# A change to a kernel

A Trainium2 kernel in raw Bass. Each change is traced through the code before it is run; then its result is given, and at the end why.

## The inputs

From the reference program:

~~~python
D_MODEL = 1024
BATCH = 1
SEQ = 256
DEPTH = 2
MEM_LEN = 256
HEAD_DIM = 64
SELF_WIDTH = 3 * D_MODEL // 4
N_MOBA_HEADS = SELF_WIDTH // HEAD_DIM
N_DIFF_HEADS = SELF_WIDTH // (2 * HEAD_DIM)
N_MEM_HEADS = 4
MEM_WIDTH = N_MEM_HEADS * HEAD_DIM
A_IN = 3 * SELF_WIDTH + MEM_WIDTH
B_IN = SELF_WIDTH + MEM_WIDTH
D_FF = 4 * D_MODEL
MOBA_BLOCK = 256
MOBA_TOPK = 3
Q_BLOCK = 128
MOBA_Q_CHUNK = 32
ROPE_THETA = 10000.0
EPS = 1e-6
NEG = -1e30
N_A_LAYERS = DEPTH // 2
N_B_LAYERS = DEPTH - N_A_LAYERS
N_HEADS = 16
HEAD_DIM_2 = D_MODEL // N_HEADS
D_FF_2 = ((8 * D_MODEL // 3 + 127) // 128) * 128
CONV_WIDTH = 3
CHUNK = 64
N_A_LAYERS_2 = DEPTH // 2
N_B_LAYERS_2 = DEPTH - N_A_LAYERS_2
RMS_EPS = 1e-6
FORGET_BIAS = 3.0
_drawn_inputs = setup_inputs
def setup_inputs(seed=0):
    out = dict(first_inputs(seed))
    for name, value in second_inputs(seed + 1).items():
        if name != "x":
            out[name + "_2"] = value
    return out
def setup_inputs(seed=0):
    import zlib
    import numpy as np
    out = dict(_drawn_inputs(seed))
    spreads = {}
    factors = {'a_lambda': 4.633,
     'a_subln': 2.685,
     'a_mem_norm': 8.0,
     'kv_norm': 6.894,
     'b_norm_attn': 8.0,
     'b_mem_norm': 8.0,
     'b_norm_mlp': 3.401,
     'fox_pre_g_2': 2.785}
    for name, (base, spread) in spreads.items():
        noise = np.random.default_rng([zlib.crc32(name.encode()), seed]).standard_normal(out[name].shape)
        drawn = base * np.exp(spread * noise) if base else spread * noise
        out[name] = __import__('jax').numpy.asarray(drawn.astype(out[name].dtype))
    for name, factor in factors.items():
        out[name] = (out[name] * factor).astype(out[name].dtype)
    return out
~~~

## The kernel

This version passes the check below. Parts that the changes do not touch are left out, as marked.

~~~python
import math
from contextlib import ExitStack
import numpy as np
import concourse.bass as bass
from concourse import mybir
P = 128
D = 1024
TOK = 256
KT = D // P
HEAD = 64
SELF_W = 3 * D // 4
MEM_W = D - SELF_W
# ... lines 13 to 75 left out
def build_program(nc, ins, out):
# ... lines 77 to 82 left out
    with ctx:
        def sb(name, shape, dt=f32):
            return ctx.enter_context(nc.sbuf_tensor(name, shape, dt))
        def sem(name):
            return ctx.enter_context(nc.semaphore(name))
# ... lines 88 to 96 left out
        H = sb("H", [P, KT, TOK])
# ... lines 98 to 125 left out
        rstd = sb("rstd", [P, TOK])
# ... lines 127 to 131 left out
        with ExitStack() as mlp:
            def mlp_sb(name, shape, dt=f32):
                return mlp.enter_context(nc.sbuf_tensor(name, shape, dt))
            a_hi = mlp_sb("a_hi", [P, D_FF // P, TOK], f32r)
            a_lo = mlp_sb("a_lo", [P, D_FF // P, TOK], f32r)
            c_buf2 = mlp_sb("conv_buf", [P, 4, TOK])
# ... lines 138 to 144 left out
        u_buf = H[:, 0:4, :]
        m_buf = H[:, 4:6, :]
# ... lines 147 to 164 left out
        bank = [ctx.enter_context(nc.psum_tensor(f"bank{b}", [P, 2 * TOK], f32)) for b in range(8)]
# ... lines 166 to 179 left out
        tile_out = sem("tile_out")
# ... lines 181 to 213 left out
        tap1_ready = sem("tap1_ready")
        m_ready = sem("m_ready")
# ... lines 216 to 226 left out
        sub_lo = sem("sub_lo")
        wf_in = sem("wf_in")
        wf_split = sem("wf_split")
        f_logits = sem("f_logits")
        f_abs = sem("f_abs")
        f_log = sem("f_log")
        f_cum = sem("f_cum")
        f_saved = sem("f_saved")
        f_row_in = [sem(f"f_row_in{b}") for b in range(2)]
        f_ready = sem("f_ready")
        out_done = sem("out_done")
        xr_done = sem("xr_done")
        xr_out = sem("xr_out")
        gain_in = sem("gain_in")
        gain_squared = sem("gain_squared")
        gain_joined = sem("gain_joined")
        y_half = sem("y_half")
        y_squared = sem("y_squared")
        y_first_ready = sem("y_first_ready")
        y_rstd = sem("y_rstd")
        x_new = sem("x_new")
        x_squared = sem("x_squared")
        x_mean_ready = sem("x_mean_ready")
        xt_done = sem("xt_done")
        block = ctx.enter_context(nc.Block())
        OPERANDS = {"mem_a": (0, 1), "in_a": (8, 1), "mem_b": (16, 1), "up_a": (24, 1), "in_b": (32, 2),
                    "q_b": (33, 2), "up_b": (48, 1), "in_sb": (56, 1), "up_sb": (64, 1), "in_fox": (72, 2),
                    "q_fox": (73, 2), "up_fox": (88, 1)}
        GAIN_OF = {"mem_a": "a_mem_norm", "mem_b": "b_mem_norm", "in_a": "a_norm_attn", "up_a": "a_norm_mlp",
                   "q_b": "b_norm_attn", "in_b": "kv_norm", "up_b": "b_norm_mlp", "in_sb": "joint",
                   "up_sb": "ffn_pre_g_2.0", "in_fox": "kv_norm_g_2", "q_fox": "fox_pre_g_2",
                   "up_fox": "ffn_pre_g_2.1"}
        NORMS = {n: i for i, n in enumerate(
            ["in_a", "mem_a", "up_a", "in_b", "up_b", "in_sb", "final", "up_sb",
             "in_fox", "up_fox"])}
        MS_AFTER = {"in_a": 3, "up_a": 1, "in_b": 2, "up_b": 1, "in_sb": 3, "up_sb": 1, "in_fox": 3,
                    "up_fox": 1}
        UNROLLED = ("down_b",)
        TOGETHER = ("up_sb", "up_fox")
        TOKEN_NORMS = ("up_sb", "in_fox", "up_fox")
        TOKEN_STAGES = list(TOKEN_K)
        CHUNK = 2 * P
        VALUE_PIECES = 4
        ROPE_PAIRS = SELF_W // P
        SUMMED = len(heads["stick"]) - 4
        LAST_TILE = {name: plan[name]["tiles"] - plan[name]["values"] - 1 for name in ("in_b", "in_sb")}
        joint_gain, joint_root = lam_in[:, 0, 0:KT], lam_in[:, 1, 0:KT]
        joint_eps = lam_in[:, 2, 0:1]
        def gain(name, k):
            if name == "joint":
                return joint_gain[:, bass.ds(k, 1)]
            return gains[:, GAINS.index(name), bass.ds(k, 1)]
        def operand_count(name, i, per, k):
            first, step = OPERANDS[name]
            return i * (per * step) + (first + step * k + 1)
        PRODUCTS = {"up_a": 0, "up_b": D_FF // P, "up_sb": 2 * D_FF // P, "up_fox": 2 * D_FF // P + D_FF2 // P}
        DOWN_OF = {"down_a": "up_a", "down_b": "up_b"}
        FIRST_TAP = {"up_sb": 0, "up_fox": 2 * D_FF2 // P}
        OUT_BANK = (0, 1, 4, 5)
        FIRST = slice(0, KT * P // 2)
        SQUARED = {name: {(0, 0): 1, (1, 0): 2 if name.startswith("out") else 3,
                          (0, 1): 3 if name.startswith("out") else 2, (1, 1): 4} for name in TOKEN_K}
        X_NEW = ((1, 2, 3, 6), (4, 5, 7, 8))
        MEMORY_K, LAST_K = (SELF_W // P, SELF_W // P + 1), SELF_W // P - 1
        TOKEN_BANK = {(0, 0): 0, (0, 1): 1, (1, 0): 4, (1, 1): 5}
        def token_out(name, group, tt):
            ends = [s for s, (of, _) in enumerate(token_units(name)) if of == group][-1]
            if tt == 0:
                return y_half, 2 * TOKEN_STAGES.index(name) + group + 1
            return units_done, plan[name]["unit"] + ends + 1
        def transposed_x(k):
            return bank[(3, 6, 4, 2)[k % 4]][:, k // 4 * TOK:(k // 4 + 1) * TOK]
        by_n = {u["n"]: u for units in heads.values() for u in units}
        DIFF_TILES = 6
        CONSTS = [(ident, "ident"), (rope_c, "rope_c"), (rope_s, "rope_s"),
                  (mask_in, "mask_in"), (mask_ex, "mask_ex"), (subln, "subln"),
                  (conv, "conv"), (lam_in, "lam"), (b_f, "b_f")]
        def in_turns(x):
            return x.rearrange("p (h a) -> p a h", h=2)
        def halves_of(x):
# ... lines 307 to 312 stand in the diff
        def output_feature_tile(u):
            return u["j"] + (SELF_W // P if u["mem"] else 0)
        def attention_units(name):
            return [u for kind in FUSED[name] for u in heads[kind]]
        def pair_of(name):
            units = attention_units(name)
            def pair(p):
                return units[2 * p:2 * p + 2] if 0 <= p < len(units) // 2 else []
            return pair
        def transposed_bank(u):
            return bank[6] if u["diff"] or u["half"] == 0 else bank[2]
        by_tile = {u["tile"]: u for u in by_n.values()}
        def left_bank(tile):
            u = by_tile[tile]
            return (sub_out, u["j"] + 1) if u["diff"] else (o_out, u["plain"] + 1)
        def values_before(name):
            return VALUE_PIECES * list(FUSED).index(name)
        def fused_tiles(name):
            return plan[name]["tiles"] - plan[name]["values"] + (plan["mem_b"]["tiles"] if name == "in_a" else 0)
        def fused(name, tile, step, lags, tail={}):
            tiles, pairs = fused_tiles(name), len(attention_units(name)) // 2
            between, behind = step
            for s in range(LAG[name] + pairs + lags):
                if 2 * s < tiles:
                    tile(2 * s)
                if (s, 0) in tail:
                    tail[s, 0]()
                between(s - LAG[name])
                if 2 * s + 1 < tiles:
                    tile(2 * s + 1)
                if (s, 1) in tail:
                    tail[s, 1]()
                behind(s - LAG[name])
                if (s, 2) in tail:
                    tail[s, 2]()
        @block.sync
        def _(sp):
            sp.dma_start(gains[:], ins["gains"]).then_inc(gains_in, 16)
            halves = [slice(h * KT // 2, (h + 1) * KT // 2) for h in range(2)]
            def opening():
                w = ins["w_mem_a"]
                sp.dma_start(raw[:, 0, FIRST], w[0, :, FIRST]).then_inc(first_in, 16)
                sp.dma_start(ZM[:, halves[0], :], ins["mem"][:, halves[0], :]).then_inc(mem_in[0], 16)
                sp.dma_start(raw[:, 0, FIRST.stop:], w[0, :, FIRST.stop:]).then_inc(raw_in[0], 16)
                sp.dma_start(ZM[:, halves[1], :], ins["mem"][:, halves[1], :]).then_inc(mem_in[1], 16)
                for u in range(1, RING):
                    sp.dma_start(raw[:, u, 0:KT * P], w[u, :, :]).then_inc(raw_in[u], 16)
                for h in range(2):
                    sp.dma_start(X[:, halves[h], :], ins["x"][:, halves[h], :]).then_inc(x_in[h], 16)
                sp.dma_start(ones[:], ins["ones"]).then_inc(ones_in, 16)
            def load(g, f, part, free, slot):
                at, k = sum(g["ks"][:part]), g["ks"][part]
                sp.wait_ge(lo_ready, free)
                sp.dma_start(raw[:, slot, 0:k * P],
                             ins["w_" + g["name"]][f, :, at * P:(at + k) * P]).then_inc(raw_in[slot], 16)
            def rotate(name, j):
                pair = ROPE_PAIRS * list(FUSED).index(name) + j
                sp.wait_ge(tile_out, plan[name]["tile"] + 2 * j + 4)
                if pair >= 2:
                    sp.wait_ge(roped, pair - 1)
                at = 2 * (pair % 2)
                for piece in range(4):
                    src, dst = 32 * (piece ^ 1), 32 * piece
                    sp.dma_start(ROT[dst:dst + 32, at:at + 2, :],
                                 Z[src:src + 32, 2 + 2 * j:4 + 2 * j, :]).then_inc(rot_in[pair % 2], 16)
            def forget_rows(j):
                if j == 0:
                    sp.wait_ge(x_new, 2 * KT)
                    sp.wait_ge(f_saved, 16)
                if j >= 2:
                    sp.wait_ge(s_out, heads["forget"][2 * j - 3]["n"] + 1)
                at = 2 * (j % 2)
                sp.dma_start(forget_buf[:, at:at + 2, 0:TOK],
                             f_rows[2 * j:2 * j + 2, :].partition_broadcast(P)).then_inc(f_row_in[j % 2], 16)
            forget_at = {plan["in_fox"]["unit"] + 15 + 2 * j: j for j in range(HEADS2 // 2)}
            rotations = {}
            for name in ("in_a", "in_b"):
                for j in range(ROPE_PAIRS):
                    rotations[plan[name]["unit"] + plan[name]["values"] + 3 + 2 * j + 2 * RING - 2] = (name, j)
            for name in order:
# ... lines 393 to 437 left out
        def _(pe):
            n_ms, n_vt = [0], [0]
            def values(name):
# ... lines 441 to 446 left out
                for s, (group, _, width, k_tiles) in enumerate(value_units(name)):
# ... lines 448 to 453 left out
                    for at, k in enumerate(k_tiles):
# ... lines 455 to 460 left out
                        for tt in range(2):
                            dst, tokens = bank[2 * group + tt][:, 0:width], slice(tt * P, (tt + 1) * P)
                            if ahead and tt == 1:
                                nc.tensor.matmul(bank[0][:, 0:width], h1_lo[:, k, 0:P], in_turns(w_hi[:, slot, w]),
# ... lines 465 to 470 left out
                        for tt in range(1 if ahead else 0, 2):
                            dst, tokens = bank[2 * group + tt][:, 0:width], slice(tt * P, (tt + 1) * P)
# ... lines 473 to 507 left out
            def residual_half(half):
# ... lines 509 to 511 left out
                for tt in range(2):
                    for kk in range(4):
                        last = nc.tensor.transpose(bank[4 + tt][:, kk * P:(kk + 1) * P],
                                                   X[:, 4 * half + kk, tt * P:(tt + 1) * P], ident[:])
                last.then_inc(xr_done, 1)
            def query_key_tile(name, s, src_hi, src_lo):
# ... lines 518 to 524 left out
                for k in range(KT):
                    w = slice(k * P, (k + 1) * P)
                    dst, slot = bank[s % 2][:, 0:TOK], unit % RING
# ... lines 528 to 531 left out
            def token_gemm(name, src_hi, src_lo, operand_tile, start=0, stop=None):
                g = plan[name]
                units = token_units(name)
                def products(s, tt):
                    group, k0 = units[s]
                    slot, tokens = (g["unit"] + s) % RING, slice(tt * P, (tt + 1) * P)
                    for k in (k0, k0 + 1):
                        w = slice((k - k0) * TOKEN_WIDTH, (k - k0 + 1) * TOKEN_WIDTH)
                        dst = bank[TOKEN_BANK[group, tt]][:, 0:TOKEN_WIDTH]
# ... lines 541 to 545 left out
                for s, (group, k0) in list(enumerate(units))[start:stop]:
# ... lines 547 to 570 left out
                    for k, tt in sorted(passes, key=lambda at: at[1]) if ends else passes:
                        w, tokens = slice((k - k0) * TOKEN_WIDTH, (k - k0 + 1) * TOKEN_WIDTH), slice(tt * P, (tt + 1) * P)
                        dst = bank[TOKEN_BANK[group, tt]][:, 0:TOKEN_WIDTH]
# ... lines 574 to 580 left out
            def out_part(name, s, k_tiles):
                g = plan[name]
                slot, dst = (g["unit"] + s) % RING, bank[OUT_BANK[s]][:, 0:TOK]
# ... lines 584 to 597 left out
            def out_tiles(name, parts):
# ... lines 599 to 601 left out
                for s in range(RING, g["tiles"]):
                    slot, dst = (g["unit"] + s) % RING, bank[OUT_BANK[s % RING]][:, 0:TOK]
# ... lines 604 to 611 left out
            def gemm(name, src_hi, src_lo, operand_tile=None):
# ... lines 613 to 615 left out
                def trip(i, first=False, done=0):
                    for s in range(done, body * nk):
# ... lines 618 to 627 left out
                        for k in range(k_tiles):
                            w = slice(k * P, (k + 1) * P)
                            begin, end = part == 0 and k == 0, part == nk - 1 and k == k_tiles - 1
                            dst = bank[b][:, 0:TOK]
# ... lines 632 to 644 left out
                def together():
                    units = MS_AFTER[name] + 1
                    first_rows(name)
                    for k in range(KT):
                        pe.wait_ge(h_hi, operand_count(name, 0, 0, k))
                        w = slice(k * P, (k + 1) * P)
                        for s in range(units):
# ... lines 652 to 654 left out
                            dst, slot = bank[s][:, 0:TOK], (g["unit"] + s) % RING
# ... lines 656 to 658 left out
                        for s in range(units):
                            dst, slot = bank[s][:, 0:TOK], (g["unit"] + s) % RING
# ... lines 661 to 678 left out
            def mean_square(columns=False):
                norm = list(NORMS)[n_ms[0]]
                if norm in TOKEN_NORMS:
                    pe.wait_ge(x_mean_ready, TOKEN_NORMS.index(norm) + 1)
                    pe.wait_ge(rstd_ready, n_ms[0])
                    for tt in range(2):
                        last = nc.tensor.matmul(bank[7][:, tt * P:(tt + 1) * P],
# ... lines 686 to 696 left out
                last = nc.tensor.matmul(bank[7][:, 0:TOK], ones[:, 0:P], src[:], start=True, stop=True)
                for tt in range(2 if columns else 0):
                    last = nc.tensor.matmul(bank[7][:, TOK + tt:TOK + tt + 1], sumsq[:, tt * P:(tt + 1) * P],
# ... lines 700 to 702 left out
            def final_mean_square():
                nc.tensor.matmul(bank[6][:, 0:TOK], ones[:, 0:P], rstd_mem[:], start=True, stop=True).then_inc(ms_done, 1)
                n_ms[0] += 1
            def keep_warm(src, count, at=6):
                for _ in range(count):
                    nc.tensor.matmul(bank[at][:, 0:TOK], src[:, 0:P], src[:], start=True, stop=True)
            def transpose_values(src, first, tiles):
                for j in range(first, first + tiles, 2):
                    if n_vt[0]:
                        pe.wait_ge(vt_out, n_vt[0])
                    for tt in range(2):
                        for jj in range(2):
                            last = nc.tensor.transpose(bank[6][:, tt * TOK + jj * P:tt * TOK + (jj + 1) * P],
# ... lines 716 to 718 left out
            def attention(name):
# ... lines 720 to 731 left out
                def scores(two):
# ... lines 733 to 739 left out
                    for qt in range(2):
                        width = w0 if qt == 0 else TOK
                        for u in two:
                            rows = slice(HEAD * u["half"], HEAD * (u["half"] + 1))
                            dst = bank[4 + u["half"]][:, qt * w0:qt * w0 + width]
# ... lines 745 to 763 left out
                def outputs(two):
# ... lines 765 to 769 left out
                    dst = bank[(7, 3)[two[1]["tile"] % 2]]
# ... lines 771 to 782 left out
                def sub_square(u):
# ... lines 784 to 787 left out
                    nc.tensor.matmul(bank[2][:, j % 2 * TOK:(j % 2 + 1) * TOK], ones[:, 0:P], square[:, j % 2, :],
# ... lines 789 to 856 left out
            for k in range(KT):
                dst = bank[6][:, 0:TOK]
# ... lines 859 to 870 left out
        def run_projection(eng, name, lead, split, before=None, after=None, middle=None, opening=()):
# ... lines 872 to 921 left out
        def _(act):
# ... lines 923 to 936 left out
            def high(name, src, dst, i, per, k):
                nc.scalar.activation(dst[:, i * per + k, :], src[:, i * per + k, :], ACT.Identity,
# ... lines 939 to 970 left out
            def token_stage(name, entry=()):
                g, t = plan[name], TOKEN_STAGES.index(name)
                units = token_units(name)
                junk = square[:].rearrange("p b c -> p (b c)")
                def output_squared(group, tt):
                    act.wait_ge(*token_out(name, group, tt))
                    if SQUARED[name][group, tt] > 1:
                        act.wait_ge(y_squared, 4 * t + SQUARED[name][group, tt] - 1)
                    elif t:
                        act.wait_ge(x_squared, 4 * t)
                    nc.scalar.activation(junk, bank[TOKEN_BANK[group, tt]][:, 0:TOKEN_WIDTH], ACT.Square,
                                         scale=D ** -0.5,
                                         accum_out=y_part[:, group, tt:tt + 1]).then_inc(y_squared, 1)
                def output_scale(tt):
                    act.wait_ge(y_first_ready, 2 * t + tt + 1)
                    act.wait_ge(y_squared, 4 * t + SQUARED[name][1, tt])
                    link(nc.scalar.activation(y_log[:, tt:tt + 1], y_part[:, 1, tt:tt + 1], ACT.Ln,
                                              bias=y_first[:, tt:tt + 1]))
                    nc.scalar.activation(y_scale[:, tt:tt + 1], y_log[:, tt:tt + 1], ACT.Exp,
                                         scale=-0.5).then_inc(y_rstd, 1)
                for s, (group, k0) in enumerate(units):
                    ends = k0 == TOKEN_K[name] - 2
                    mixed, last_norm = name.startswith("out"), t == len(TOKEN_STAGES) - 1
                    if s == len(units) - 1:
                        for tt in range(2):
                            if mixed:
                                output_squared(0, tt)
                            output_squared(1, tt)
                            output_scale(tt)
                            if tt == 0 and not mixed and not last_norm:
                                split(0, RING, g["unit"] + s + RING - 1, KT)
                    elif ends and not mixed:
                        for tt in range(2):
                            output_squared(0, tt)
                    if g["unit"] + s + RING < total_units and s < len(units) - 2:
                        split(0, RING, g["unit"] + s + RING, KT)
                    if s in entry:
                        entry[s]()
            def new_operands(t, operands):
                junk = square[:].rearrange("p b c -> p (b c)")
                for k in range(KT):
                    act.wait_ge(xt_done, KT * t + k + 1)
                    for operand, dst in operands:
                        nc.scalar.activation(dst[:, k, :], transposed_x(k), ACT.Identity,
                                             scale=gain(GAIN_OF[operand], k)).then_inc(h_hi, 1)
                    if k == 1:
                        first = plan[operands[0][0]]["unit"]
                        split(0, RING, first + (RING - 2 if operands[0][0].startswith("up") else RING - 1), KT)
                    if k % 4 == 3:
                        half = k // 4
                        act.wait_ge(x_new, KT * t + X_NEW[1][2 * half + 1])
                        for tt in range(2):
                            act.wait_ge(*((x_squared, 4 * t + 2 * half + tt) if half or tt else (y_squared, 4 * t + 4)))
                            nc.scalar.activation(junk, x_tok[:, tt, half * TOKEN_WIDTH:(half + 1) * TOKEN_WIDTH],
                                                 ACT.Square, scale=D ** -0.5,
                                                 accum_out=x_part[:, half, tt:tt + 1]).then_inc(x_squared, 1)
                if operands[0][0].startswith("up"):
                    split(0, RING, plan[operands[0][0]]["unit"] + RING - 1, KT)
            def out_projection(name, operand):
                g = plan[name]
                for s in range(g["tiles"]):
                    if s < RING:
                        split(0, RING, g["unit"] + s + RING, KT)
                    act.wait_ge(tile_out, g["tile"] + s + 1)
                    high(operand, X, h2_hi, 0, 0, s)
                    squared(operand, X[:, s, :], 0, 0, s)
                    if s >= RING:
                        split(0, RING, g["unit"] + s + RING, KT)
            def relu(name):
                base, first_tile = PRODUCTS[name], plan[name]["tile"]
                def tile(i, done, b, first):
                    act.wait_ge(tile_out, i * 4 + (first_tile + b + 1))
                    nc.scalar.activation(a_hi[:, i * 4 + b, :], u_buf[:, b, :], ACT.Square).then_inc(a_hi_ready, 1)
                return tile
            def conv_high(name, i, b):
                pair = b // 2 - 1
                act.wait_ge(prod_ready, i * 2 + (PRODUCTS[name] + pair + 1))
                nc.scalar.copy(a_hi[:, i * 2 + pair, :], prod[:, pair % 2, :]).then_inc(a_hi_ready, 1)
            def conv_gelu(name):
                base, tap0, first_tile = PRODUCTS[name], FIRST_TAP[name], plan[name]["tile"]
                layer = 0 if name == "up_sb" else 1
                def tile(i, done, b, first):
# ... lines 1053 to 1064 stand in the diff
                        nc.scalar.activation(gate[:, pair, :], c_buf2[:, b - 1, :],
                                             ACT.Gelu_apprx_tanh).then_inc(gelu_ready, 1)
                        if not (first and b == 1):
                            conv_high(name, i, b - 1)
                return tile
            def project(name, before=None, after=None, middle=None):
                run_projection(act, name, RING, split, before, after, middle,
                               [("middle", 0), ("split", 0), ("middle", 1), ("after", 0), ("split", 1),
                                ("after", 1)])
            def norm_scale(columns=False):
                act.wait_ge(ms_done, n_norm[0] + 1)
                token = list(NORMS)[n_norm[0]] in TOKEN_NORMS
                scale = 1.0 if token else 1.0 / D
                eps = joint_eps if n_norm[0] == NORMS["in_sb"] else eps_col[:]
                dst = rstd_mem if n_norm[0] in (NORMS["mem_a"], NORMS["final"]) else rstd
                src = bank[6 if n_norm[0] == NORMS["final"] else 7][:, 0:TOK]
                if columns:
                    act.wait_ge(v_out, VALUE_PIECES * n_columns[0])
                    n_columns[0] += 1
                    link(nc.scalar.activation(log_ms_col[:], x_mean if token else bank[7][:, TOK:TOK + 2], ACT.Ln,
                                              scale=scale, bias=eps))
                    nc.scalar.activation(rstd_col[:], log_ms_col[:], ACT.Exp, scale=-0.5).then_inc(col_ready, 1)
                if n_norm[0] == NORMS["final"]:
                    act.wait_ge(rstd_ready, n_norm[0])
                link(nc.scalar.activation(log_ms[:], src, ACT.Ln, scale=scale, bias=eps))
                nc.scalar.activation(dst[:], log_ms[:], ACT.Exp, scale=-0.5).then_inc(rstd_ready, 1)
                n_norm[0] += 1
            def load_gelu():
                nc.scalar.preload_act_table(ACT.Gelu_apprx_tanh)
            def load_exp():
                nc.scalar.preload_act_table_set("natural_log_exp_and_others")
            def load_gate():
                act.wait_ge(prod_ready, PRODUCTS["up_b"] + D_FF // P)
                nc.scalar.dma_start(H[:, 0:KT // 2, :].rearrange("p a (b c) -> p (a b) c", c=P),
                                    ins["w_f"]).then_inc(wf_in, 16)
            def gate_high():
                act.wait_ge(wf_in, 16)
                nc.scalar.copy(wf_hi[:],
                               H[:, 0:KT // 2, :].rearrange("p a (b c) -> p (a b) c", c=P)).then_inc(wf_split, 1)
            def memory_operand(s):
                for k in range(4 * s, 4 * s + 4):
                    high("mem_b", ZM, h2_hi, 0, 0, k)
            def memory_squares(first):
                for k in (first, first + 1):
                    squared("mem_a", ZM[:, k, :], 0, 0, k)
            def values(name, middle=None):
                g = plan[name]
                units = value_units(name)
                for s, (group, first, width, k_tiles) in enumerate(units):
                    split(0, RING, g["unit"] + s + RING, KT)
                    if s == MS_AFTER[name]:
                        norm_scale(columns=True)
                    if name == "in_sb" and s == MS_AFTER[name]:
                        norm_scale()
                    if name == "in_a" and s < 2:
                        memory_operand(s)
                    if name == "in_a" and s in (2, 4, 5):
                        memory_squares((0, None, 4, 6)[s - 2])
                    if name == "in_sb" and s == 7:
                        residual_half(0)
                    if k_tiles.stop == KT:
                        act.wait_ge(units_done, g["unit"] + s + 1)
                        act.wait_ge(col_ready, n_columns[0])
                        for tt in range(2):
                            nc.scalar.activation(v_tok[:, tt, first:first + width],
                                                 bank[2 * group + tt][:, 0:width], ACT.Identity,
                                                 scale=rstd_col[:, tt:tt + 1]).then_inc(v_out, 1)
                    if name == "in_a" and s == 3:
                        memory_squares(2)
            def split_early(unit):
                split(0, RING, unit, KT)
                early.add(unit)
            def query_key_tile(name, s):
                g = plan[name]
                split(0, RING, g["unit"] + g["values"] + s + RING, KT)
            def residual_half(half):
                act.wait_ge(xr_done, half + 1)
                for tt in range(2):
                    nc.scalar.copy(x_tok[:, tt, half * TOKEN_WIDTH:(half + 1) * TOKEN_WIDTH],
                                   bank[4 + tt][:]).then_inc(xr_out, 1)
            def copy_values(dst, first, tiles):
                for j in range(0, tiles, 2):
                    act.wait_ge(vt_done, n_vt[0] + 1)
                    nc.scalar.copy(dst[:, :, (first + j) * P:(first + j + 2) * P],
                                   bank[6][:].rearrange("p (t c) -> p t c", t=2)).then_inc(vt_out, 1)
                    n_vt[0] += 1
            def attention(name):
# ... lines 1152 to 1190 left out
                def out_hi(u):
                    j = u["j"]
                    act.wait_ge(o_done, u["t"] + 1)
                    src = bank[(7, 3)[u["tile"] % 2]][:, 0:TOK]
# ... lines 1195 to 1201 left out
                def sub_scale(u):
# ... lines 1203 to 1206 left out
                    link(nc.scalar.activation(log_ms[:], bank[2][:, j % 2 * TOK:(j % 2 + 1) * TOK], ACT.Ln,
# ... lines 1208 to 1307 left out
        def _(dve):
# ... lines 1309 to 1325 left out
            def evict(name, s):
# ... lines 1327 to 1330 left out
                dst, scale = (Z[:, s, :] if s < 16 else None), rstd
# ... lines 1332 to 1334 left out
                nc.vector.tensor_tensor(halves_of(dst), product(s % 2), halves_of(scale[:]),
# ... lines 1336 to 1344 left out
                for s in range(len(value_units(name))):
                    split(0, RING, g["unit"] + s + RING - 1, KT)
                    if s in behind:
                        behind[s]()
            def gate_low():
                dve.wait_ge(wf_split, 1)
                nc.vector.tensor_tensor(wf_lo[:], H[:, 0:KT // 2, :].rearrange("p a (b c) -> p (a b) c", c=P),
                                        wf_hi[:].bitcast(f32), ALU.subtract).then_inc(wf_split, 1)
            def first_half(u):
                dve.wait_ge(first_hi, u + 1)
                nc.vector.tensor_tensor(w_lo[:, u, FIRST], raw[:, u, FIRST], w_hi[:, u, FIRST].bitcast(f32),
                                        ALU.subtract).then_inc(first_lo, 1)
            def second_half(u):
                dve.wait_ge(hi_ready, u + 1)
                nc.vector.tensor_tensor(w_lo[:, u, FIRST.stop:], raw[:, u, FIRST.stop:],
                                        w_hi[:, u, FIRST.stop:].bitcast(f32), ALU.subtract).then_inc(lo_ready, 1)
            def scale_memory():
                dve.wait_ge(rstd_ready, NORMS["mem_a"] + 1)
                dve.wait_ge(h_lo, operand_count("mem_b", 0, 0, KT - 1))
                dve.wait_ge(sum_done, 2 * KT)
                for u in range(RING):
                    nc.vector.tensor_tensor(ZM[:, u, :], Z[:, 8 + u, :], rstd_mem[:],
                                            ALU.mult).then_inc(mem_scaled, 1)
            def take_memory(u):
                dve.wait_ge(units_done, u + 1)
                nc.vector.tensor_copy(halves_of(Z[:, 8 + u, :]), product(u)).then_inc(tile_out, 1)
            def low(name, src, dst_hi, dst_lo, i, per, k):
                at = i * per + k
                dve.wait_ge(h_hi, operand_count(name, i, per, k))
                nc.vector.scalar_tensor_tensor(dst_lo[:, at, :], src[:, at, :], gain(GAIN_OF[name], at),
                                               dst_hi[:, at, :].bitcast(f32), ALU.mult,
                                               ALU.subtract).then_inc(h_lo, 1)
            def residual(name, operands, behind=None):
                per = plan[name]["body"]
                def tile(i, done, b, first):
                    dve.wait_ge(units_done, done)
                    x = halves_of(X[:, i * per + b, :])
                    nc.vector.tensor_tensor(x, product(b), x, ALU.add).then_inc(tile_out, 1)
                    for operand, hi, lo in operands:
                        low(operand, X, hi, lo, i, per, b)
                    if behind is not None and (i, b) == behind[:2]:
                        behind[2]()
                return tile
            def out_projection(name, operand):
                g = plan[name]
                for s in range(g["tiles"]):
                    dve.wait_ge(units_done, g["unit"] + s + 1)
                    x = halves_of(X[:, s, :])
                    nc.vector.tensor_tensor(x, product(OUT_BANK[s % RING]), x, ALU.add).then_inc(tile_out, 1)
                    if s < g["tiles"] - 1:
                        split(0, RING, g["unit"] + s + RING - 1, KT)
                    if s:
                        low(operand, X, h2_hi, h2_lo, 0, 0, s - 1)
                low(operand, X, h2_hi, h2_lo, 0, 0, g["tiles"] - 1)
                split(0, RING, g["unit"] + g["tiles"] + RING - 2, KT)
            def split_product(i, per, m, slot, dst):
                dve.wait_ge(prod_ready, i * per + (m + 1))
                dve.wait_ge(a_hi_ready, i * per + (m + 1))
                nc.vector.tensor_tensor(a_lo[:, dst, :], prod[:, slot, :], a_hi[:, dst, :].bitcast(f32),
                                        ALU.subtract).then_inc(a_ready, 1)
            def relu(name):
                base = PRODUCTS[name]
                def before(i, done, b, first):
                    dve.wait_ge(units_done, done)
                    dve.wait_ge(rstd_ready, NORMS[name] + 1)
                    dve.wait_ge(a_ready, i * 4 + (base + b + 1))
                    nc.vector.scalar_tensor_tensor(halves_of(u_buf[:, b, :]), product(b), 0.0, halves_of(rstd[:]),
                                                   ALU.max, ALU.mult).then_inc(tile_out, 1)
                def after(i, done, b, first):
                    split_product(i, 4, base + b, b % 2, i * 4 + b)
                return before, after
            def conv_low(name, i, b):
                pair = b // 2 - 1
                split_product(i, 2, PRODUCTS[name] + pair, pair % 2, i * 2 + pair)
            def conv_taps(name):
                tap0, first_tile = FIRST_TAP[name], plan[name]["tile"]
                layer = 0 if name == "up_sb" else 1
                def before(i, done, b, first):
                    dve.wait_ge(units_done, done)
                    dve.wait_ge(rstd_ready, NORMS[name] + 1)
# ... lines 1425 to 1436 stand in the diff
                        conv_low(name, i, b - 1)
                return before, after
            def project(name, before=None, after=None):
                run_projection(dve, name, RING - 1, split, before, after, None,
                               [("split", 0), ("before", 0), ("before", 1), ("split", 1), ("after", 0),
                                ("after", 1)])
            def join_gains():
                final, pre = (gains[:, GAINS.index(name), :] for name in ("final_norm", "sb_pre_g_2"))
                nc.vector.memset(joint_eps, EPS * EPS)
                nc.vector.tensor_tensor(joint_root, final, final, ALU.mult).then_inc(gain_squared, 1)
                nc.vector.tensor_tensor(joint_gain, final, pre, ALU.mult).then_inc(gain_joined, 1)
                dve.wait_ge(gain_joined, 1)
            def final_rows(tiles):
                dve.wait_ge(rstd_ready, NORMS["final"] + 1)
                for k in tiles:
                    nc.vector.scalar_tensor_tensor(X[:, k, :], X[:, k, :], gain("final_norm", k), rstd_mem[:],
                                                   ALU.mult, ALU.mult).then_inc(x_changed, 1)
            def token_stage(name, operands=(), entry=()):
                g, t = plan[name], TOKEN_STAGES.index(name)
                units = token_units(name)
                last_norm = t == len(TOKEN_STAGES) - 1
                def output(group, tt):
                    if tt == 0 and group == 0:
                        dve.wait_ge(gain_in, 32 if t < 2 else 64)
                    part = slice(group * TOKEN_WIDTH, (group + 1) * TOKEN_WIDTH)
                    dve.wait_ge(y_squared, 4 * t + SQUARED[name][group, tt])
                    nc.vector.tensor_tensor(y_tok[:, tt, part], bank[TOKEN_BANK[group, tt]][:, 0:TOKEN_WIDTH],
                                                   g_tok[:, t % 2, part], ALU.mult).then_inc(tile_out, 1)
                def update(tt, first, width):
                    part = slice(first, first + width)
                    dve.wait_ge(y_rstd, 2 * t + tt + 1)
                    nc.vector.scalar_tensor_tensor(x_tok[:, tt, part], y_tok[:, tt, part], y_scale[:, tt:tt + 1],
                                                   x_tok[:, tt, part], ALU.mult, ALU.add).then_inc(x_new, 1)
                def lows(k):
                    dve.wait_ge(h_hi, operand_count(operands[-1][0], 0, 0, k))
                    for operand, hi, lo in operands:
                        nc.vector.scalar_tensor_tensor(lo[:, k, :], transposed_x(k), gain(GAIN_OF[operand], k),
                                                       hi[:, k, :].bitcast(f32), ALU.mult,
                                                       ALU.subtract).then_inc(h_lo, 1)
                def first_part(tt):
                    dve.wait_ge(y_squared, 4 * t + SQUARED[name][0, tt])
                    nc.vector.tensor_scalar(y_first[:, tt:tt + 1], y_part[:, 0, tt:tt + 1], EPS, None,
                                            ALU.add).then_inc(y_first_ready, 1)
                mixed = name.startswith("out")
                ended = [s for s, (group, k0) in enumerate(units) if group == 0][-1] + 1
                for s in range(len(units)):
                    if s == ended and not mixed:
                        for tt in range(2):
                            first_part(tt)
                            output(0, tt)
                    if g["unit"] + s + RING - 1 < total_units and s < len(units) - 1:
                        split(0, RING, g["unit"] + s + RING - 1, KT)
                    if s in entry:
                        entry[s]()
                following = g["unit"] + len(units) + RING - 2
                if mixed:
                    first_part(0)
                    output(0, 0)
                output(1, 0)
                dve.wait_ge(tile_out, g["tile"] + (2 if mixed else 3))
                if last_norm:
                    update(0, 0, TOKEN_WIDTH)
                    update(0, TOKEN_WIDTH, TOKEN_WIDTH)
                    output(1, 1)
                    update(1, 0, TOKEN_WIDTH)
                    dve.wait_ge(tile_out, g["tile"] + 4)
                    update(1, TOKEN_WIDTH, TOKEN_WIDTH)
                    return
                update(0, 0, CHUNK)
                update(0, CHUNK, CHUNK)
                if mixed:
                    first_part(1)
                    output(0, 1)
                    dve.wait_ge(tile_out, g["tile"] + 3)
                update(0, 2 * CHUNK, CHUNK)
                update(1, 0, CHUNK)
                update(1, CHUNK, CHUNK)
                output(1, 1)
                lows(0)
                lows(1)
# ... lines 1517 to 1533 left out
            def attention(name):
# ... lines 1535 to 1540 left out
                def masked(u):
# ... lines 1542 to 1551 left out
                    b = bank[4 + n % 2]
# ... lines 1553 to 1602 left out
                def out_lo(u):
                    dve.wait_ge(o_hi_out, u["plain"] + 1)
                    j = output_feature_tile(u)
                    nc.vector.tensor_tensor(o_lo[:, j, :], bank[(7, 3)[u["tile"] % 2]][:, 0:TOK],
# ... lines 1607 to 1715 left out
            link(nc.vector.tensor_tensor(halves_of(f_x), product(6), halves_of(rstd[:]), ALU.mult))
# ... lines 1717 to 1727 left out
        def _(pool):
# ... lines 1729 to 1784 left out
            def relu(name):
                base, first_tile = PRODUCTS[name], plan[name]["tile"]
                with pool.Fori(0, plan[name]["trips"]) as i:
                    for b in range(4):
                        pool.wait_ge(tile_out, i * 4 + (first_tile + b + 1))
                        pool.wait_ge(a_ready, i * 4 + (base + b + RING - 1))
                        nc.gpsimd.tensor_tensor(prod[:, b % 2, :], u_buf[:, b, :], u_buf[:, b, :],
                                                ALU.mult).then_inc(prod_ready, 1)
            def conv_products(name):
                base, tap0 = PRODUCTS[name], FIRST_TAP[name]
                def trip(i):
                    for b in range(4):
                        pair = base + b // 2
                        pool.wait_ge(m_ready, i * 4 + (tap0 + b + 1))
                        pool.wait_ge(tap1_ready, i * 4 + (tap0 + b + 1))
                        c = c_buf2[:, b, 2:TOK]
                        nc.gpsimd.tensor_tensor(c, c, m_buf[:, b % 2, 0:TOK - 2], ALU.add).then_inc(taps_done, 1)
                        if b % 2:
                            pool.wait_ge(taps_done, i * 4 + (tap0 + b + 1))
                            pool.wait_ge(gelu_ready, i * 2 + (pair - PRODUCTS["up_sb"] + 1))
                            pool.wait_ge(a_ready, i * 2 + (pair + RING - 1))
                            nc.gpsimd.tensor_tensor(prod[:, b // 2, :], gate[:, b // 2, :], c_buf2[:, b, :],
# ... lines 1807 to 1906 left out
~~~

## The check

Each version is built for the chip and then run in the instruction-level simulator with its race detector on. The run must end, and the outputs must be finite and agree with the reference within bounds. A version can fail by a data race, a semaphore race, a deadlock, NaN or inf, wrong values, a read of memory that it has not written, or a refusal by the build. The simulator fills memory that was never written with NaN and refuses most reads of bytes that still belong to an earlier tile.

## Change 1, to the kernel above

~~~diff
--- before.py
+++ after.py
@@ -307,6 +307,8 @@
             return x.rearrange("p (h a) -> p h a", h=2)
         def product(b):
             return bank[b][:, 0:TOK].rearrange("p (a h) -> p h a", h=2)
+        def conv_u(b):
+            return bank[4 + b % 2][:, 0:TOK]
         def geometry(u):
             w0 = TOK if u["mem"] else P
             return w0, w0 + TOK
@@ -1053,12 +1055,12 @@
                     pair = b // 2
                     act.wait_ge(tile_out, i * 4 + (first_tile + b + 1))
                     act.wait_ge(prod_ready, i * 2 + (base + pair - 1))
-                    nc.scalar.activation(c_buf2[:, b, :], u_buf[:, b % 2, :], ACT.Identity,
+                    nc.scalar.activation(c_buf2[:, b, :], conv_u(b), ACT.Identity,
                                          scale=conv[:, layer, 2, bass.ds(i * 4 + b, 1)],
                                          bias=conv[:, layer, 3, bass.ds(i * 4 + b, 1)]).then_inc(tap2_ready, 1)
                     if not (first and b < 2):
                         act.wait_ge(taps_done, i * 4 + (tap0 + b - 1))
-                    nc.scalar.activation(m_buf[:, b % 2, :], u_buf[:, b % 2, :], ACT.Identity,
+                    nc.scalar.activation(m_buf[:, b % 2, :], conv_u(b), ACT.Identity,
                                          scale=conv[:, layer, 0, bass.ds(i * 4 + b, 1)]).then_inc(m_ready, 1)
                     if b % 2:
                         act.wait_ge(taps_done, i * 4 + (tap0 + b))
@@ -1425,12 +1427,13 @@
                     if not first or b >= 2:
                         dve.wait_ge(m_ready, i * 4 + (tap0 + b - 1))
                         dve.wait_ge(tap1_ready, i * 4 + (tap0 + b - 1))
-                    nc.vector.tensor_tensor(halves_of(u_buf[:, b % 2, :]), product(b), halves_of(rstd[:]),
+                    nc.vector.tensor_tensor(halves_of(conv_u(b)), product(b), halves_of(rstd[:]),
                                             ALU.mult).then_inc(tile_out, 1)
                 def after(i, done, b, first):
+                    dve.wait_ge(m_ready, i * 4 + (tap0 + b + 1))
                     dve.wait_ge(tap2_ready, i * 4 + (tap0 + b + 1))
                     dve.wait_ge(tile_out, i * 4 + (first_tile + b + 1))
-                    nc.vector.scalar_tensor_tensor(c_buf2[:, b, 1:TOK], u_buf[:, b % 2, 0:TOK - 1],
+                    nc.vector.scalar_tensor_tensor(c_buf2[:, b, 1:TOK], conv_u(b)[:, 0:TOK - 1],
                                                    conv[:, layer, 1, bass.ds(i * 4 + b, 1)],
                                                    c_buf2[:, b, 1:TOK], ALU.mult, ALU.add).then_inc(tap1_ready, 1)
                     if b % 2 and not (first and b == 1):
~~~

### Trace

1. Hunks in order.
   - `conv_u(b)` is added, naming `bank[4 + b % 2][:, 0:TOK]`, fp32, 1 KiB of a 2 KiB bank.
   - In `conv_gelu`, both activations read `conv_u(b)` instead of `u_buf[:, b % 2, :]`. Their outputs `c_buf2`, `m_buf` and their increments `tap2_ready`, `m_ready` stay.
   - In `conv_taps.before`, the VectorE product is written to `conv_u(b)`.
   - In `after`, a wait on `m_ready` at `i*4 + tap0+b+1` is added, and in0 becomes `conv_u(b)[:, 0:TOK - 1]`.

2. Operand legality. `before` has in0 `product(b)` in PSUM, in1 `rstd` in SBUF, output fp32 in PSUM. `after` has in0 in PSUM, while `c_buf2` and the conv scalar are in SBUF. Each has one PSUM tensor input, the limit in the Trainium skill's PSUM page, and the write is 4-byte. `halves_of` splits 256 into 2 x 128 on a 2-D slice, the same shape as before. Pool must not touch PSUM: `conv_products` reads only `c_buf2`, `m_buf` and `gate`. Legal throughout.

3. Can ACT and VectorE meet in one bank? Trip 0, b=0: `before` writes bank 4 and raises `tile_out`; ACT waits for it, reads bank 4 twice, then raises `m_ready` to tap0+1. `after(0)` waits for tap0+1 on both `m_ready` and `tap2_ready`, so both ACT reads have ended before VectorE reads bank 4. Meanwhile `before(1)` may write bank 5, a different bank. The new wait is what separates the second activation from the tap read.

4. Reuse of a bank. b=2 writes bank 4 after `m_ready >= tap0+1` and `tap1_ready >= tap0+1`, so ACT and the tap read of tile 0 are finished. In trip 5, b=0 waits for 20+tap0-1 = tap0+19, the count after trip 4's tile 2, the previous owner of bank 4. In trip 10, the last of 44/4 = 11, b=3 waits for tap0+42, the count after tile 41, previous owner of bank 5. The parity agrees everywhere. `after(b)` also waits on its own `tile_out`, covering VectorE's write before its read.

5. Does the added wait close a cycle? ACT's `m_ready` for tile b waits for `taps_done >= i*4+tap0+b-1`, tile b-2. Pool's add for that tile needs `m_ready` and `tap1_ready` of b-2, both produced earlier. At b=2, Pool may first have to finish the preceding trip's product, pair 2i-1; ACT's first activation already waits for `base+2i`, the same pair. At b=0, the add for the preceding trip's tile 2 follows product 2i-2, whose gelu came in ACT's tile 1 of that trip and whose `a_ready` need is an older pair. At b=1 or 3 no later tap is needed before `m_ready`; ACT's wait for tile b-1's taps comes after that increment. The first trip skips the wait for b<2. No cycle.

6. Who holds banks 4 and 5 on entry? `transposed_x(2)` and `transposed_x(6)` lie in bank 4. ACT's highs raise `h_hi`; `together` waits for every k's `h_hi`. VectorE's lows read the same bank earlier in its program, and the first write waits on `units_done`. Bank 5 last held group 1 of the preceding token stage: ACT's square raises `y_squared`, awaited by `output(1, 1)`, which itself reads the bank on VectorE earlier. The new operands follow that stage's updates. The exact update wait is in left-out lines, so no claim is made about its value.

7. Does PE write these banks during the up projection? `together` takes `bank[s]` for s = 0, 1; the products use 0 to 3, the norm uses 7, and `keep_warm` defaults to 6. Calls with another `at` are left out, and apart from step 6's transposes in bank 4 nothing printed for this projection selects 4 or 5.

8. Exit side. The down stage uses banks 0, 1 for group 0 and 4, 5 for group 1. For a non-out stage, VectorE evicts group 0 at `ended`, after group 0's last unit, which needs every activation tile. The last pair's split follows the gelu and Pool product, hence all taps and both ACT reads of tiles 42 and 43. Group 1's printed position comes after. PE's exact waits are left out; they give this order if they cover this data dependence.

9. Values. The source is fp32 in either memory, column 0 of `c_buf2` still comes from ACT, and tap shifts are unchanged. `m_ready` is raised by ACT alone in the printed code, so the new wait is met by one stream.

10. Weighing: the riskiest access is VectorE's tap read beside ACT's second read in one bank; `dve.wait_ge(m_ready, i * 4 + (tap0 + b + 1))` closes it. The residual risk is a hidden PE use of bank 4 or 5. The forecast is a pass.

Verdict before the run: it passes the check (chance of passing: 86 in 100).

### Result

The version passed the check. It also gave the right result on a Trainium2 chip.

## Why change 1 passed

A near version failed with a data race:

~~~text
PsumBankConflict: PSUM bank conflict (core 0): DVE READ(bank4) and the earlier Activation READ(bank4) both use PSUM bank 4, partitions 0-31, and nothing orders them: the earlier instruction is Activation instruction #700 and engine DVE is only synchronized with Activation instructions through #699.
Prior Instruction I-8615 : ACT Activation out=[dt.float32@H_set+1024:[[2048, 128], [1, 256]]] in=[dt.float32@bank4_set:[[512, 128], [1, 256]], 0, dt.float32@conv_sb_set:[[352, 128], [1, 1]], 0] func=ActivationFunctionType.Identity  update:S[m_ready]++1
[cut]
~~~

From that version to this one:

~~~diff
--- before.py
+++ after.py
@@ -1431,4 +1431,5 @@
                                             ALU.mult).then_inc(tile_out, 1)
                 def after(i, done, b, first):
+                    dve.wait_ge(m_ready, i * 4 + (tap0 + b + 1))
                     dve.wait_ge(tap2_ready, i * 4 + (tap0 + b + 1))
                     dve.wait_ge(tile_out, i * 4 + (first_tile + b + 1))
~~~

Moving the convolution's u tile from SBUF to PSUM makes two reads a hazard. ACT reads `conv_u(b)` twice: for `c_buf2` (raising `tap2_ready`), then for `m_buf` (raising `m_ready`). VectorE's tap reads the same bank. The old `after` wait on `tap2_ready` covers only the first ACT read. The added `dve.wait_ge(m_ready, i * 4 + (tap0 + b + 1))` covers the second.

The near version lacks exactly that line. Its message names a DVE read of bank 4 and Activation #700, whose output `H_set+1024` is `m_buf` slot 0 (4 x 256 elements into the row) and which updates `m_ready`. DVE was synchronized only through #699, likely the `c_buf2` activation that raises `tap2_ready`. The part of the message shown here does not print the DVE instruction; it is likely the tap, the read that the added wait precedes.

The rule comes from the message and the Trainium skill's PSUM page: two engines may not use one bank and quadrant at once, reads against reads included. In SBUF the two reads of `u_buf` were harmless. Reuse by tile b+2 is held by the `m_ready` and `tap1_ready` waits in `before`.

The trace in hindsight. The forecast was right. Step 3 decided it: it placed the danger at ACT's second read and closed it with the added wait, which the near run confirms. Step 4's counts recompute: tap0+19 after tile 18, and tap0+42 after tile 41. Step 5's pairs agree too. Steps 6, 7 and 8 rest partly on left-out lines: the update waits, the projection's bank choice, calls of `keep_warm`, and the order of `token_units`. Step 5's "older pair" also needs the unprinted starting value of `a_ready`. The pass settles these doubts for the simulated run: no conflict on entry or exit of banks 4 and 5, and no deadlock. The correct chip result is reported separately.

To carry over. When a tile read by both ScalarE and VectorE moves from SBUF to PSUM, check that every read on one engine is ordered with the other's, for instance by a semaphore raised by the last reading instruction; one raised by an earlier one does not cover it.
